# A change to a kernel

A Trainium2 kernel in Tile. Each change is traced through the code before it is run; then its result is given, and at the end why.

## The inputs

From the reference program:

~~~python
D_MODEL = 1024
BATCH = 1
SEQ = 1024
DEPTH = 2
DEC_BATCH = 8
DEC_SEQ = 8
PAST_LEN = 512
PAGE_SIZE = 128
N_META = 16
N_A_LAYERS = DEPTH // 2
N_B_LAYERS = DEPTH - N_A_LAYERS
H_A = 8
DK_A = D_MODEL // (2 * H_A)
DV_A = D_MODEL // H_A
CHUNK_A = 64
GATE_CAP = 15.0
H_B = 16
DH_B = D_MODEL // H_B
Q_BLOCK = 128
D_FF = -(-8 * D_MODEL // (3 * 256)) * 256
EPS = 1e-6
kernel_name = 'fox_mlstm_yoco_step'
_drawn_inputs = setup_inputs
def setup_inputs(seed: int = 0) -> dict:
    key = jax.random.key(seed)
    ks = jax.random.split(key, 32)
    f32 = jnp.float32
    n_pages = PAST_LEN // PAGE_SIZE
    n_phys = (DEC_BATCH * n_pages * 5) // 4
    HK, HV, HD = H_A * DK_A, H_A * DV_A, H_B * DH_B
    def nrm(k, shape, scale=1.0):
        return jax.random.normal(k, shape, f32) * scale
    def gain(k, shape):
        return 1.0 + 0.05 * jax.random.normal(k, shape, f32)
    page_table = jax.random.permutation(ks[8], n_phys)[:DEC_BATCH * n_pages].reshape(DEC_BATCH, n_pages).astype(jnp.int32)
    return {
        'x_prompt': nrm(ks[0], (BATCH, SEQ, D_MODEL)),
        'x_sample': nrm(ks[1], (DEC_BATCH, DEC_SEQ, D_MODEL)),
        'state_C': nrm(ks[2], (N_A_LAYERS, DEC_BATCH, H_A, DK_A, DV_A), 0.5),
        'state_n': nrm(ks[3], (N_A_LAYERS, DEC_BATCH, H_A, DK_A), 0.5),
        'state_m': nrm(ks[4], (N_A_LAYERS, DEC_BATCH, H_A)),
        'cache_k': nrm(ks[5], (n_phys, PAGE_SIZE, H_B, DH_B)),
        'cache_v': nrm(ks[6], (n_phys, PAGE_SIZE, H_B, DH_B)),
        'cache_logf': jax.nn.log_sigmoid(3.0 + nrm(ks[7], (n_phys, PAGE_SIZE, H_B))),
        'page_table': page_table,
        'meta_tokens': nrm(ks[9], (N_META, D_MODEL)),
        'norm_a': gain(ks[10], (N_A_LAYERS, D_MODEL)),
        'w_in_a': nrm(ks[11], (N_A_LAYERS, D_MODEL, 2 * HK + 2 * HV + 2 * H_A), D_MODEL ** -0.5),
        'b_ig_a': nrm(ks[12], (N_A_LAYERS, H_A), 0.5),
        'b_fg_a': 3.0 + nrm(ks[13], (N_A_LAYERS, H_A), 0.5),
        'mh_norm_a': gain(ks[14], (N_A_LAYERS, H_A, DV_A)),
        'w_out_a': nrm(ks[15], (N_A_LAYERS, HV, D_MODEL), HV ** -0.5),
        'norm_kv': gain(ks[16], (D_MODEL,)),
        'w_kvf': nrm(ks[17], (D_MODEL, 2 * HD + H_B), D_MODEL ** -0.5),
        'b_fg_b': 3.0 + nrm(ks[18], (H_B,), 0.5),
        'k_norm_b': gain(ks[19], (DH_B,)),
        'norm_b': gain(ks[20], (N_B_LAYERS, D_MODEL)),
        'w_qo_b': nrm(ks[21], (N_B_LAYERS, D_MODEL, HD + D_MODEL), D_MODEL ** -0.5),
        'q_norm_b': gain(ks[22], (N_B_LAYERS, DH_B)),
        'w_out_b': nrm(ks[23], (N_B_LAYERS, HD, D_MODEL), HD ** -0.5),
        'norm_ffn': gain(ks[24], (DEPTH, D_MODEL)),
        'w_gate_up': nrm(ks[25], (DEPTH, D_MODEL, 2 * D_FF), D_MODEL ** -0.5),
        'w_down': nrm(ks[26], (DEPTH, D_FF, D_MODEL), D_FF ** -0.5),
        'norm_final': gain(ks[27], (D_MODEL,)),
    }
def setup_inputs(seed=0):
    import zlib
    import numpy as np
    out = dict(_drawn_inputs(seed))
    spreads = {}
    factors = {'cache_logf': 2.945, 'norm_b': 8.0, 'q_norm_b': 8.0}
    for name, (base, spread) in spreads.items():
        noise = np.random.default_rng([zlib.crc32(name.encode()), seed]).standard_normal(out[name].shape)
        drawn = base * np.exp(spread * noise) if base else spread * noise
        out[name] = __import__('jax').numpy.asarray(drawn.astype(out[name].dtype))
    for name, factor in factors.items():
        out[name] = (out[name] * factor).astype(out[name].dtype)
    return out
~~~

## The kernel

This version passes the check below. Parts that the changes do not touch are left out, as marked.

~~~python
from contextlib import ExitStack
import concourse.bass as bass
import concourse.tile as tile
from concourse import mybir
from concourse.masks import make_identity
F32 = mybir.dt.float32
F32R = mybir.dt.float32r
I32 = mybir.dt.int32
AF = mybir.ActivationFunctionType
ALU = mybir.AluOpType
AX = mybir.AxisListType
PSUM = bass.MemoryType.PSUM
DRAM = bass.MemoryType.DRAM
P = 128
D = 1024
KT = D // P
NB, NQ = 8, 8
NS = NB * NQ
NM = 16
SEQ = 1024
T0 = NS + NM
T = T0 + SEQ
NP = NM + SEQ
TT = [(0, T0)] + [(T0 + P * i, T0 + P * (i + 1)) for i in range(SEQ // P)]
NT = len(TT)
GRP = [(0, 1, 2), (3, 4, 5), (6, 7, 8)]
TS = [(TT[g[0]][0], TT[g[-1]][1]) for g in GRP]
SL = max(b - a for a, b in TS)
HA, DK, DV = 8, 64, 128
HB, DH = 16, 64
DFF = 2816
NF = DFF // P
PAGE, NPG = 128, 4
# ... lines 34 to 39 left out
LOW = (7, 8, 9, 6)
# ... lines 41 to 47 left out
PURE = (15, 2, 11, 0)
class PairWeights:
    def __init__(self, net, w, slots, H):
        self.net, self.w, self.H, self.slots = net, w, H, slots
        self.both = [(slots[2 + g], slots[LOW[g]]) for g in range(4)]
        self.at = {r: (g, i) for g, b in enumerate(BLOCKS) for i, r in enumerate(b)}
    def raw(self, x, f, k, n=1):
        at, o = (self.slots[f], 0) if x < 2 else (self.H[x % 2], f * KT * P)
# ... lines 56 to 79 left out
    def sums(self, x, part=slice(None)):
# ... lines 81 to 89 left out
    def split(self, x, g):
        runs = []
# ... lines 92 to 97 left out
        for r, n, _ in runs:
            src = self.source(x, r, n)
# ... lines 100 to 102 left out
class Mix:
    def __init__(self, net, H, g, pp):
        self.net, self.nc, self.H, self.g, self.pp = net, net.nc, H, g, pp
# ... lines 106 to 108 left out
    def add(self, o, a, b, pool=False):
# ... lines 110 to 112 left out
    def cast(self, r, src, sign=1.0):
# ... lines 114 to 117 left out
    def rest(self, r, src, sign=1.0):
        hi, lo = self.X[r]
# ... lines 120 to 127 left out
        ps = self.pp.tile([P, 512], F32, name=net.uid("nps"), tag="n")
# ... lines 129 to 142 left out
        self.nc.scalar.activation(y, y, AF.Copy, scale=self.net.gain[:, self.g + m : self.g + m + 1])
# ... lines 144 to 203 left out
class Net:
    def __init__(self, ctx, tc, I, O):
        self.ctx, self.tc, self.nc, self.I, self.O = ctx, tc, tc.nc, I, O
        self.n = 0
    def pool(self, name, bufs=1, **kw):
        if kw.get("space") is not DRAM:
            kw.setdefault("reuse_waits", "tile")
        return self.tc.tile_pool(name=name, bufs=bufs, **kw)
    def uid(self, s):
        self.n += 1
        return f"{s}_{self.n}"
    def mm3(self, ps, sh, sl, mh, ml, first, last):
        mm = self.nc.tensor.matmul
        mm(ps, sh, mh, start=first, stop=False)
        mm(ps, sh, ml, start=False, stop=False)
        mm(ps, sl, mh, start=False, stop=last)
    def consts(self):
        nc, I = self.nc, self.I
# ... lines 222 to 224 left out
        self.ident = c.tile([P, P], F32, name="ident")
# ... lines 226 to 247 left out
    def load_w(self, pieces, g=None, nk=KT, keep=None, later=None):
        nc = self.nc
        n = sum(p.shape[1] for p in pieces)
        new = lambda pool, nm, dt, bufs: pool.tile([P, max(nk * n, self.wmin)], dt, name=self.uid(nm), tag=nm, bufs=bufs)[
            :, : nk * n].rearrange("p (k n) -> p k n", k=nk)
        if self.slots:
            x = self.slot
            cut = lambda t: t[:, : nk * n].rearrange("p (k n) -> p k n", k=nk)
            raw = cut(self.slots[x % 2])
            self.slot += 1
        else:
            raw = new(self.wp, "wraw", F32, self.wbufs[0])
        if self.slots and not keep:
            hi, lo = (cut(self.slots[y]) for y in (2 + x % 4, LOW[x % 4]))
        else:
            pool, bufs = (keep, 1) if keep else (self.wp, self.wbufs[1])
            hi, lo = (new(pool, nm, F32R, bufs) for nm in ("whi", "wlo"))
# ... lines 265 to 318 left out
    def tm_proj(self, pieces, g, pp, tag, bufs, evac, then=None, halves=None, only=None):
        n = sum(p.shape[1] for p in pieces)
        halves = halves or [self.tm_half(pieces, g, z) for z in range(2)]
        for i, (t0, t1) in enumerate(TT):
# ... lines 323 to 335 left out
        t0, t1 = TS[t]
# ... lines 337 to 345 left out
    def norm_x(self, H, t, g, sp, pp, inplace=False, psum=False):
        nc = self.nc
        t0, t1 = TS[t]
        n = t1 - t0
        ps = pp.tile([P, 512], F32, name=self.uid("nps"), tag="n")
# ... lines 351 to 378 left out
        nc, tc, I, O, ctx = self.nc, self.tc, self.I, self.O, self.ctx
# ... lines 380 to 410 left out
    def mlp(self, H, w, l, heads=None, cb=None, early=None):
# ... lines 412 to 414 left out
        self.sums = {}
# ... lines 416 to 418 left out
        with self.pool(self.uid("nsp")) as sp, self.pool(self.uid("npp"), bufs=2, space=PSUM) as pn:
# ... lines 420 to 447 left out
            with ExitStack() as c:
# ... lines 449 to 458 left out
                first = ExitStack()
                first.enter_context(self.tc.manual_schedule(engines={E.PE, E.SP, *([E.DVE] if heads else [])}))
                for m in range(len(ws), KT):
                    cut = lambda a: a[:, : KT * P].rearrange("p (k n) -> p k n", k=KT)
                    if cb:
                        raw = cut(slots[m % 3 - 1]) if m % 3 else wp.tile([P, KT, P], F32, name=self.uid("woraw"), tag="raw", bufs=1)
                    else:
                        raw = cut(slots[1 - m % 2])
# ... lines 467 to 575 left out
def load_x(self, sq, split):
    nc, I = self.nc, self.I
    with self.pool("lx", bufs=2) as lp, self.pool("lxp", bufs=2, space=PSUM) as pp:
# ... lines 579 to 609 left out
        for i, (t0, t1) in enumerate(TT):
# ... lines 611 to 619 left out
            hs = lp.tile([P, KT, P], F32, name="hs")
# ... lines 621 to 662 left out
def phase_a(self, vt):
    nc, I, O = self.nc, self.I, self.O
# ... lines 665 to 670 left out
    with ExitStack() as c3:
# ... lines 672 to 683 left out
        st = c3.enter_context(self.pool("stA", bufs=3))
# ... lines 685 to 706 left out
        pp = c3.enter_context(self.pool("ppA", bufs=2, space=PSUM))
# ... lines 708 to 800 left out
    nc, I = self.nc, self.I
# ... lines 802 to 814 left out
        on = sp.tile([P, PAST], F32, name="cso")
        ps = pp.tile([P, 512], F32, name="csps")
        for n in range(NPG):
            nc.tensor.transpose(ps[:, n * P : n * P + P], lp[:, n].rearrange("p b h -> p (b h)"), self.ident)
        nc.scalar.activation(lt, ps, AF.Copy, scale=-1.0)
# ... lines 820 to 825 left out
def rec_prep(self, kp, gates, rp, pp):
    nc, I, O = self.nc, self.I, self.O
    tm, den, ssq = self.fin
    if True:
# ... lines 830 to 871 left out
        if True:
# ... lines 873 to 878 left out
            e, w, li, lf, b, m = (rp.tile([HA, T], F32, name=s) for s in ("eA", "wA", "li", "lf", "bA", "mA"))
            for dst, src in ((li, gates[:, :, :8]), (lf, lf_)):
                yield
                for q in range(3):
                    ps = pp.tile([HA, 512], F32, name=self.uid("rps"), tag="r")
                    i0 = (0, 3, 6)[q]
                    base = TT[i0][0]
# ... lines 886 to 926 left out
            for i0, i1 in ((0, 1), (1, 5), (5, NT)):
                ps = pp.tile([P, 4, 104], F32, name=self.uid("tps"), tag="r")
                L = TT[i0][1] - TT[i0][0]
# ... lines 930 to 941 left out
    nc, I, O = self.nc, self.I, self.O
# ... lines 943 to 1028 left out
def last_state(self, C, nn, rp, pp):
# ... lines 1030 to 1032 left out
    ps = pp.tile([P, P], F32, name="nnp", tag="cps")
    nc.tensor.transpose(ps[:4, :], nn, self.ident)
# ... lines 1035 to 1038 left out
def chunk_load(self, i, rp, pp, kp, C, v, qkD, eD, wD, tm, eb=None):
    nc = self.nc
    t0, t1 = TT[i]
    L = t1 - t0
# ... lines 1043 to 1051 left out
    for o, src in loads if i else loads[1:]:
        q.dma_start(o, src)
# ... lines 1054 to 1057 left out
def first_load(self, R, sp):
    nc, I = self.nc, self.I
# ... lines 1060 to 1064 left out
    n0 = R["n0"] = sp.tile([32, 2, DK], F32, name="n0")
# ... lines 1066 to 1068 left out
    for j in range(4):
        nc.gpsimd.dma_start(n0[j * 8 : j * 8 + 8], I["state_n"][0, 2 * j : 2 * j + 2].rearrange("a h k -> h a k"))
@_add(Net)
def first_sums(self, R, pp):
    nc = self.nc
    ps = pp.tile([P, 512], F32, name="n0p", tag="sps")
    nc.tensor.transpose(ps[:, :32], R["n0"].rearrange("p a k -> p (a k)"), self.ident[:32, :32])
    nc.vector.tensor_copy(R["C0"][:, :, :, DV], ps[:, :32].rearrange("p (j h) -> p j h", h=HA))
@_add(Net)
def chunk_decay(self, i, R, tm, mask):
    nc = self.nc
    L = TT[i][1] - TT[i][0]
# ... lines 1081 to 1086 left out
def chunk_scores(self, i, R, rp, pp, kp, C, v, qkD, eD, wD, tm, f):
    nc = self.nc
    L = TT[i][1] - TT[i][0]
    qk, eb, qw = R["qk"], R["eb"], R["qw"]
    sps = [pp.tile([P, 4, P], F32, name=f"sps{i}{g}", tag="sps") for g in range(2)]
    for j in range(4):
        for g in range(2):
            r = slice(g * 64, g * 64 + 64)
# ... lines 1095 to 1099 left out
    for j in range(4):
        nc.tensor.transpose(kps[:L, j, :], qk[:, 4 + j, :L], self.ident)
# ... lines 1102 to 1117 left out
def chunk_state(self, i, R, pp, kp, C, v, qkD, eD, wD, tm, wcP, f):
    nc = self.nc
    Cn, Cw = C[i % 2], C[2]
    s = slice(NS, T0) if i == 0 else slice(0, P)
    for z in range(2):
        js = slice(2 * z, 2 * z + 2)
        ps = pp.tile([P, 2, DV + 1], F32, name=f"cp{i}{z}", tag="cps")
# ... lines 1125 to 1136 left out
def chunk_out(self, i, R, rp, pp, kp, C, v, qkD, eD, wD, tm, den, ssq, f, sp=None, exp=None):
    nc = self.nc
    L = TT[i][1] - TT[i][0]
    Cp = C[(i + 1) % 2]
    at, qw = R["eb"], R["qw"]
    W = 96
    nps = []
    def done(ps, g, hs):
        hx = slice(hs[0], hs[0] + 3, 2)
        nc.vector.tensor_copy(den[:L, i, hx], ps[:L, :, DV])
        if i == 0:
            y = R["y"][g]
            nc.scalar.copy(y[:L], ps[:L, :, :DV])
            nps.append((y, hx))
        else:
            nc.scalar.copy(v(i)[:L, hx, :DV], ps[:L, :, :DV])
    new = lambda g: pp.tile([P, 2, DV + 1], F32, name=f"nps{i}{g}", tag="nps")
    if i == 0:
        for g, hs in enumerate(((0, 2), (4, 6), (1, 3), (5, 7))):
            f(4 if g else 8)
            ps = new(g)
            for x, h in enumerate(hs):
# ... lines 1159 to 1161 left out
                for a in range(2):
                    rr = slice(a * 64, a * 64 + 64)
# ... lines 1164 to 1167 left out
                for j in range(4):
                    nc.tensor.matmul(o, qm[:, j * T0 : (j + 1) * T0], R["C0"][:, j, h, :], start=False, stop=(j == 3))
            done(ps, g, hs)
    else:
        for z in range(2):
# ... lines 1173 to 1175 left out
            ps = [new(2 * z + a) for a in range(2)]
# ... lines 1177 to 1180 left out
            for x in range(2):
                for a in range(2):
                    r = slice(a * 64, a * 64 + 64)
# ... lines 1184 to 1195 left out
def squares(self, i, rp, v, ssq, junk=None):
    L = TT[i][1] - TT[i][0]
# ... lines 1198 to 1202 left out
def first_states(self, R, sp, pp, v, wcS, bm, f):
# ... lines 1204 to 1217 left out
    L = T0
# ... lines 1219 to 1228 left out
    ps = pp.tile([P, P], F32, name="nnp", tag="cps")
    nc.tensor.transpose(ps[:32, :], nn, self.ident)
# ... lines 1231 to 1236 left out
def norm_heads(self, t, v, rp):
    nc = self.nc
    tm, den, ssq = self.fin
    g = slice(3 * t, 3 * t + 3)
# ... lines 1241 to 1249 left out
    nc.scalar.activation(f, f, AF.Sqrt, scale=1.0 / DV, bias=self.eps)
# ... lines 1251 to 1253 left out
    def part(x, i):
        L = TT[i][1] - TT[i][0]
# ... lines 1256 to 1258 left out
    parts = [lambda x=x, i=i: part(x, i) for x, i in enumerate(GRP[t])]
    if t == 2:
        self.late = parts
        yield
    for p in parts:
# ... lines 1264 to 1266 left out
def gate_head(self, t, h, v, og, pp, tag):
    nc = self.nc
    yh, yl = self.X[t] if h else self.new_x(t)
    g0, g1 = TS[t]
    n = g1 - g0
    ps = pp.tile([P, 512], F32, name=self.uid("ghps"), tag=tag)
    for i in GRP[t]:
        t0, t1 = TT[i]
        nc.tensor.transpose(ps[:, t0 - g0 : t1 - g0], v(i)[: t1 - t0, h, :DV], self.ident[: t1 - t0, : t1 - t0])
# ... lines 1276 to 1280 left out
def ffn(self, H, flat, l, weights, order, mix, small, each, after, end, early=None):
    nc, I = self.nc, self.I
# ... lines 1283 to 1285 left out
    size = [b - a for a, b in TS]
    hT = [self.dram.tile([P, NF, n], F32, name=f"hT{l}_{t}") for t, n in enumerate(size)]
    with self.pool(f"ffn{l}") as fp, self.pool(f"ffnp{l}", space=PSUM) as pp:
        Tx = {x: tuple(fp.tile([P, 4, SL], F32R, name=f"T{l}_{x}{s}") for s in "hl") for x in (2, 1, 4)}
        cg = ExitStack()
        gp = cg.enter_context(self.pool(f"gu{l}"))
        more = [tuple(gp.tile([P, 2, SL], F32R, name=f"U{l}_{r}{s}") for s in "hl") for r in (9, 6)]
        weights.both.append(tuple(gp.tile([P, 4 * P], F32R, name=f"wl{l}{s}") for s in "hl"))
        fs0 = gp.tile([P, SL], F32, name=f"fs{l}")
        col = lambda h, o: flat[h][:, o : o + SL]
        fs = {"s1": (self.ns[:, 0], col(2, 4 * SL)), "c15": (col(0, 6 * SL), col(2, 5 * SL)),
              "s2": (self.ns[:, 1], col(2, 6 * SL)), "e": (fs0, col(2, 7 * SL)), "t4": (col(1, 6 * SL), self.nr),
              "v2": (col(1, 7 * SL), col(0, 7 * SL))}
        turn = {"s2": "v2", "v2": "e", "e": "t4", "t4": "s2"}
        bank = lambda nm, tag: pp.tile([P, 512], F32, name=self.uid(nm), tag=tag, bufs=2 if tag == "f" else 4)
        tt = nc.vector.tensor_tensor
        add = lambda o, i, j: tt(out=o, in0=i, in1=j, op=ALU.add)
        sub = lambda o, i, j: tt(out=o, in0=i, in1=j, op=ALU.subtract)
        keep = {}
        class Unit:
            def __init__(u, x):
                u.odd, u.f, u.b, u.c = x % 2, x // 2 * 2, {}, {}
                u.at = {}
                for c in fs:
                    o = c
                    for _ in range(0 if u.odd else x // 2 % 4):
# ... lines 1312 to 1325 stand in the diff
                    u.c[c] = u.at[c]
                nc.scalar.copy(u.c[c][:, :n], u.b[b][:, :n])
            def mark(u, c, f, i, j, n=SL):
                g = lambda z: (u.b[z] if isinstance(z, int) else u.c[z])[:, :n]
                if c not in u.c:
                    u.c[c] = u.at[c]
                f(u.c[c][:, :n], g(i), g(j))
            def out(u, c, i, t):
                o, n = u.c[c], size[t]
                if u.odd:
                    tt(out=o[:, :n], in0=o[:, :n], in1=keep[t, i][:, :n], op=ALU.mult)
# ... lines 1337 to 1340 left out
            def steps(u, v):
                z = size[0]
                u.p(17, 0)
                u.copy("s1", 0)
                if v:
                    v.p(19, 0)
                u.p(15, 2)
                u.copy("c15", 2, z)
                u.p(18, 0)
                u.copy("s2", 0)
                if v:
                    v.p(14, 2)
                u.p(10, 2)
# ... lines 1354 to 1360 stand in the diff
                    v.out("s2", 0, 1)
                    v.p(3, 2)
                    v.mark("e", sub, 2, "e")
                    v.out("e", 0, 2)
                u.p(9, 0)
                u.copy("t4", 0)
                u.p(2, 1)
                u.copy("v2", 1, z)
                u.mark("t4", add, "t4", "v2", z)
                u.p(13, 2)
                yield
                u.p(12, 0)
                u.mark("s1", sub, 0, "s1")
                u.p(5, 1)
                u.p(16, 1)
                u.mark("s1", add, 1, "s1")
                u.out("s1", 1, 1)
                u.p(1, 0)
                u.mark("v2", add, 0, "v2", z)
                u.p(4, 3)
                u.mark("v2", sub, 2, "v2", z)
# ... lines 1382 to 1384 left out
                u.mark("t4", sub, 3, "t4")
                u.p(11, 0)
                u.mark("c15", add, 0, "c15", z)
                u.out("t4", 1, 2)
                u.p(0, 2)
                u.mark("c15", sub, 2, "c15", z)
                u.out("c15", 0, 0)
                yield
            def tail(u):
# ... lines 1394 to 1397 left out
                u.mark("s2", sub, 0, "s2")
                u.out("s2", 0, 1)
                u.p(3, 2)
                u.mark("e", sub, 2, "e")
                u.out("e", 0, 2)
                yield
        cut = lambda ts, n: [tuple(y.rearrange("p k n -> p (k n)")[:, i * 2 * SL : i * 2 * SL + 2 * SL] for y in ts)
# ... lines 1405 to 1408 left out
        hseq = [i for i, (t, z, c) in enumerate(seq) if z == 0 or (t, c) == (2, 0)]
        hraw, hpart, wraw, wpart = {}, {}, {}, {}
        def h_load(j):
            if j < len(hseq):
                t, z, c = seq[hseq[j]]
                n = size[t]
                y, o = ((flat[0], 0), (flat[0], 2 * SL), (flat[2], 0), (flat[2], 2 * SL))[j] if j < 4 else (
# ... lines 1416 to 1418 left out
        def h_split(j):
            if j < len(hseq):
                t, z, c = seq[hseq[j]]
                x0, x1, x2 = (cut(self.X[y], n) for y, n in ((0, 3), (1, 4), (2, 4)))
                a = [y for x in (2, 1, 4) for y in cut(Tx[x], 2)] + x2
                y = a[2] if z else [x0 + x1 + a[:4], a[4:] + x1 + a[:1], a[1:] + a[:1] + a[1:2]][t][c]
                hpart[t, c] = tuple(p[:, : 2 * size[t]].rearrange("p (k n) -> p k n", k=2) for p in y)
# ... lines 1426 to 1443 left out
        def direct(x, t):
            n, ends = size[t], []
            for f in range(2):
# ... lines 1447 to 1452 left out
                def evict(b=b, o=spare[t][f][:, :n], f=f):
                    if x:
                        g = o
                        if t == 2:
                            g = (self.nr, col(0, 7 * SL))[f]
# ... lines 1458 to 1461 left out
                ends.append(evict)
# ... lines 1463 to 1465 left out
        pure = lambda k: y(k, 0)[:, :, : size[0]]
# ... lines 1467 to 1478 left out
        for i, k in enumerate(ks):
# ... lines 1480 to 1537 left out
        weights.sums(3, slice(0, 9))
        u = Unit(2)
        for g, _ in enumerate(u.steps(None)):
            if g == 0:
                weights.split(2, 3)
            if g == 1:
# ... lines 1544 to 1546 left out
                weights.sums(3, slice(9, None))
# ... lines 1548 to 1552 left out
            if g == 3:
                weights.split(3, 2)
                weights.sums(4, slice(0, 9))
        order.close()
        with fixed():
            v = u
            for x in range(3, NF - 1):
                u = Unit(x)
                for g, _ in enumerate(u.steps(v)):
# ... lines 1562 to 1565 left out
                    if g == 1:
                        weights.sums(x + 1, slice(9, None))
                        if x + 2 < NF:
                            weights.load(x + 2)
                    if g == 3 and x + 2 < NF:
                        weights.sums(x + 2, slice(0, 9))
                v = u
        with fixed(E.DVE, E.Activation):
# ... lines 1574 to 1578 left out
            for g, _ in enumerate(u.steps(v)):
# ... lines 1580 to 1587 left out
            for g, _ in enumerate(u.tail()):
# ... lines 1589 to 1605 left out
            for i, (t, z, c) in enumerate(seq):
                n = size[t]
# ... lines 1608 to 1610 left out
                for m in range(4):
# ... lines 1612 to 1614 left out
                    ms = slice(m * P, m * P + P)
                    for k in range(2):
                        self.mm3(o, wh[:, k, ms], wl[:, k, ms], ah[:, k], al[:, k], lead and k == 0, last and k == 1)
                    if last:
                        add(H[t][:, 4 * z + m], H[t][:, 4 * z + m], o)
                        pend.append(lambda t=t, m=4 * z + m: each(t, m))
# ... lines 1621 to 1623 left out
                if last and z and t < 2:
                    pend.append(lambda t=t: ends(t))
# ... lines 1626 to 1633 left out
                if i in (2, 16, 38):
                    y = (2, 16, 38).index(i)
                    nc.gpsimd.dma_start(H[y], self.hD[:, :, TS[y][0] : TS[y][1]])
# ... lines 1637 to 1641 left out
            if after:
                end(fp, pp, after(2))
# ... lines 1644 to 1653 left out
def final(self, H, flat, t, gr, sp, pools):
    nc, O = self.nc, self.O
    pp, pn = pools
    s0 = TS[t][0]
# ... lines 1658 to 1661 left out
    squares = [self.sums[t]] + ([self.nq[:, 1, : TS[t][1] - s0]] if t == 2 else [])
    tiles = [(x, i, TT[i][0], TT[i][1]) for x, i in enumerate(GRP[t])]
# ... lines 1664 to 1666 left out
    for x, i, t0, t1 in tiles:
        L = t1 - t0
        for g in range(2):
            d = t == 2 and x
            ps = pp.tile([P, 512], F32, name=self.uid("fin"), tag="d" if d else "f", bufs=4 if d else 2)
            for k in range(4):
                nc.tensor.transpose(ps[:L, k * P : k * P + P], H[t][:, 4 * g + k, t0 - s0 : t1 - s0], self.ident)
            turned.append(ps)
            if (x, g) == (0, 1):
                for y, _, a, b in tiles:
                    for z, sq in enumerate(squares):
                        nc.tensor.matmul(ss[: b - a, y : y + 1], sq[:, a - s0 : b - s0], self.ones[:, 0:1],
                                         start=z == 0, stop=z == len(squares) - 1)
                for L, y, yy in ((T0, 0, 1), (P, 1, 3)) if t == 0 else ((P, 0, 3),):
                    nc.scalar.activation(r[:L, y:yy], ss[:L, y:yy], AF.Sqrt, scale=1.0 / D, bias=self.eps[:L])
# ... lines 1682 to 1684 left out
            for xx, gg in (((0, 0), (0, 1)) if x == 0 else ((x, g),)):
                _, ii, a, b = tiles[xx]
                L = b - a
                gs = slice(gg * 512, gg * 512 + 512)
# ... lines 1689 to 1697 left out
def first_values(self, fp, pp, norm):
# ... lines 1699 to 1701 left out
    for t in range(3):
        vs = self.ny(f"vf{t}").rearrange("p k t -> p (k t)").rearrange("p (i d) -> p i d", i=3)
        for x, i in enumerate(GRP[t]):
            m = TT[i][1] - TT[i][0]
# ... lines 1706 to 1713 left out
        self.value_rows(vs, 3 * t, slice(0, 256))
@_add(Net)
def first_weights(self, z):
    if z == 0:
        self.vhalves = []
    self.vhalves.append(self.load_w([self.I["w_kvf"][z * 512 : (z + 1) * 512, D : D + 256]], G_KV + 4 * z, nk=4))
# ... lines 1720 to 1725 left out
def value_rows(self, t, i0, cs):
# ... lines 1727 to 1729 left out
    for po, so in ((flat(O["p_v"][0]), flat(O["s_v"].rearrange("b t h d -> (b t) h d"))), (self.vD, self.vsD)):
        if i0 == 0:
            self.nc.gpsimd.dma_start(so[:, cs], t[:NS, 0, :])
            self.nc.gpsimd.dma_start(po[:NM, cs], t[NS:T0, 0, :])
        a = max(i0, 1)
        self.nc.gpsimd.dma_start(po[NM + (a - 1) * P : NM + (i0 + n - 1) * P, cs].rearrange("(i p) d -> p i d", p=P),
                                 t[:, a - i0 :, :])
@_add(Net)
def phase_b(self, ys, w7, cb):
    nc, I, O = self.nc, self.I, self.O
# ... lines 1740 to 1742 left out
    self.kS = scr("kS", [8, P, T0])
    self.og2D = scr("og2D", [8, P, T])
    self.cD = scr("cD", [HB, NP])
    self.lfD = scr("lfD", [NS, HB])
    ck = ExitStack()
    sk = ck.enter_context(self.pool("spk"))
    with self.pool("fb", bufs=2) as fp, self.pool("fbp", bufs=2, space=PSUM) as pp:
        gn = fp.tile([P, DH], F32, name="gk", bufs=1)
        nc.scalar.dma_start(gn, I["k_norm_b"].partition_broadcast(P))
        gc = fp.tile([P, 2], F32, name="gqk", bufs=1)
# ... lines 1753 to 1756 left out
        lf = fp.tile([P, NT, HB], F32, name="lfB", bufs=1)
        nc.gpsimd.memset(lf, 0.0)
        def out_rows(t, po, so, cs):
            nc.gpsimd.dma_start(so[:, cs], t[:NS, 0, :])
            nc.gpsimd.dma_start(po[:NM, cs], t[NS:T0, 0, :])
            nc.gpsimd.dma_start(po[NM:, cs].rearrange("(i p) d -> p i d", p=P), t[:, 1:, :])
        flat = lambda a: a.rearrange("t h d -> t (h d)")
        for c in (3, 1, 2):
            vs = fp.tile([P, NT, 256], F32, name=f"vst{c}", tag="vst")
            def evac(i, m, ps):
                nc.scalar.copy(vs[:m, i, :], ps[:m, :256])
                if c == 3:
                    nc.scalar.copy(lf[:m, i, :], ps[:m, 256:272])
            self.tm_proj([wkv[:, D + 256 * c : D + 256 * c + (272 if c == 3 else 256)]], G_KV, pp, "b", 4, evac)
# ... lines 1771 to 1777 stand in the diff
                masks = self.sample_masks(sk)
                self.page = {}
                self.load_page(sk, 0)
        behind = []
        for w, g, gi, dst in ((wkv, G_KV, 0, self.kD), (wqo, G_B, 1, self.qD)):
            gcol = gc[:, gi : gi + 1]
            for c in range(4):
                raw = fp.tile([P, NT, 256], F32, name=self.uid("raw"), tag="raw")
                nc.gpsimd.memset(raw[NS:, 0, :], 0.0)
                ss = fp.tile([P, NT, 4], F32, name=self.uid("ss"), tag="ss")
                nc.gpsimd.memset(ss, 1.0)
                def evac(i, m, ps):
                    nc.scalar.copy(raw[:m, i, :], ps[:m, :256])
                    sq = fp.tile([P, 256], F32, name=self.uid("sqb"), tag="sqb")
                    nc.scalar.activation(sq[:m], ps[:m, :256], AF.Square)
# ... lines 1793 to 1818 stand in the diff
                        nc.gpsimd.tensor_tensor(out=v4, in0=v4, in1=gn.unsqueeze(1).broadcast_to([P, 12, DH]),
                                                op=ALU.mult)
                    if gi == 0 and q == 2:
                        out_rows(raw, flat(O["p_k"][0]), flat(O["s_k"].rearrange("b t h d -> (b t) h d")),
                                 slice(256 * c, 256 * c + 256))
                def then(q, raw=raw, ss=ss, turn=turn):
                    qs = slice(3 * q, 3 * q + 3)
                    nc.scalar.activation(ss[:, qs], ss[:, qs], AF.Sqrt, scale=1.0 / DH, bias=self.eps)
                    nc.vector.reciprocal(ss[:, qs], ss[:, qs])
                    v4 = raw[:, qs, :].rearrange("p i (h d) -> p (i h) d", d=DH)
                    nc.vector.tensor_tensor(out=v4, in0=v4, in1=ss[:, qs, :].rearrange(
                        "p i h -> p (i h)").unsqueeze(2).broadcast_to([P, 12, DH]), op=ALU.mult)
                    if behind:
                        behind.pop()()
                    behind.append(lambda: turn(q, v4))
# ... lines 1834 to 1836 left out
        n = TS[0][1]
        ps = pp.tile([P, 512], F32, name="og0ps", tag="b", bufs=4)
        self.fm_cols(ps[:, :n], *w0, 0)
        behind.pop()()
        for x in range(2):
            s = fp.tile([P, NT, 256], F32, name=f"og0s{x}", tag="vst").rearrange("p i d -> p (i d)")[:, 1900 : 1900 + n]
# ... lines 1843 to 1846 left out
    with self.pool("spp") as sp, self.pool("sp2", bufs=2) as s2, self.pool("gb", bufs=3) as fp, \
            self.pool("spps", bufs=2, space=PSUM) as pp:
        def gates():
            for m in range(7):
# ... lines 1851 to 1853 left out
                for t, (t0, t1) in enumerate(TS):
# ... lines 1855 to 1859 left out
                    for k in range(KT):
                        self.mm3(ps[:, :n], wh[:, k, :], wl[:, k, :], xh[:, k, :], xl[:, k, :], k == 0, k == KT - 1)
                        if k == KT - 1:
                            s = fp.tile([P, SL], F32, name=self.uid("ogb"), tag="ogb")
                            nc.scalar.activation(s[:, :n], ps[:, :n], AF.Sigmoid)
                            nc.gpsimd.dma_start(self.og2D[m, :, t0:t1], s[:, :n])
                        yield
        with self.tc.manual_schedule(engines={mybir.EngineType.PE}):
            self.attend_sample(sk, sp, s2, pp, cq, ncn, masks, ys, gates())
    ck.close()
    cb.close()
# ... lines 1871 to 1879 stand in the diff
        self.log_sigmoid(fp, lf, [P, NT, HB], "B")
        nc.gpsimd.dma_start(O["s_logf"].rearrange("b t h -> (b t) h"), lf[:NS, 0, :])
        nc.gpsimd.dma_start(self.lfD, lf[:NS, 0, :])
        nc.gpsimd.dma_start(O["p_logf"][0, :NM], lf[NS:T0, 0, :])
        nc.gpsimd.dma_start(O["p_logf"][0, NM:].rearrange("(i p) h -> p i h", p=P), lf[:, 1:, :])
# ... lines 1885 to 1891 stand in the diff
                nc.tensor.transpose(ps[:, t0 - g0 : t1 - g0], lf[: t1 - t0, i, :], self.ident[: t1 - t0, : t1 - t0])
            nc.scalar.activation(lt[:, g0:g1], ps[:, : g1 - g0], AF.Copy, scale=-1.0)
        on = fp.tile([HB, NP], F32, name="onB")
        nc.gpsimd.memset(on, 1.0)
        cn = fp.tile([HB, NP], F32, name="cnB")
# ... lines 1897 to 1903 stand in the diff
    yield
@_add(Net)
def softmax_rows(self, pool, s, n, mx, cq, tag, bufs=3, divide=True):
    nc = self.nc
    L = s.shape[0]
    nb = pool.tile([P, 3], F32, name=self.uid("nb"), tag=f"nb{tag}", bufs=bufs)[:L]
    nc.vector.scalar_tensor_tensor(out=nb[:, 0:1], in0=mx, scalar=cq, in1=cq, op0=ALU.subtract, op1=ALU.subtract,
                                   reverse0=True)
    nc.scalar.activation(s[:, :n], s[:, :n], AF.Exp, bias=nb[:, 0:1], accum_out=nb[:, 1:2])
    nc.vector.reciprocal(nb[:, 2:3], nb[:, 1:2])
    if not divide:
        return nb[:, 2:3]
    nc.gpsimd.tensor_tensor(out=s[:, :n], in0=s[:, :n], in1=nb[:, 2:3].broadcast_to([L, n]), op=ALU.mult)
@_add(Net)
def sample_prep(self, sp):
    nc, I, O = self.nc, self.I, self.O
    ln = sp.tile([P, NQ], F32, name="csn")
    for b in range(NB):
        nc.gpsimd.dma_start(ln[b * HB : (b + 1) * HB, :], self.lfD[b * NQ : (b + 1) * NQ, :].rearrange("t h -> h t"))
    nc.vector.tensor_scalar_mul(ln, ln, -1.0)
    on = sp.tile([P, NQ], F32, name="cson")
# ... lines 1925 to 1939 left out
    qi = sp.tile([P, HB, NQ], F32, name="qi", tag="rm")
# ... lines 1941 to 1945 left out
def row_mask(self, tmp, out, n):
    nc = self.nc
    for h in range(P // n):
        x = tmp[:, h, :]
        nc.gpsimd.memset(x, 0.0)
        nc.gpsimd.affine_select(out=x, in_=x, compare_op=ALU.is_ge, fill=NEG, base=-n * h, pattern=[[-1, n]],
                                channel_multiplier=1)
        nc.gpsimd.affine_select(out=x, in_=x, compare_op=ALU.is_ge, fill=NEG, base=n * h + n - 1, pattern=[[0, n]],
# ... lines 1954 to 1956 left out
def sample_masks(self, sp):
# ... lines 1958 to 1960 left out
    for c in range(4):
        x = dm[32 * c : 32 * c + 32]
        nc.gpsimd.affine_select(out=x, in_=x, compare_op=ALU.is_ge, fill=0.0, base=0, pattern=[[-8, 4], [0, DH]],
                                channel_multiplier=1)
        nc.gpsimd.affine_select(out=x, in_=x, compare_op=ALU.is_ge, fill=0.0, base=7, pattern=[[8, 4], [0, DH]],
                                channel_multiplier=-1)
    m16 = sp.tile([P, NM], F32, name="m16")
    mi = sp.tile([P, P // NM, NM], F32, name="mi", tag="rm")
    self.row_mask(mi, m16, NM)
    qb = []
    for z in range(2):
        q = sp.tile([P, 8, 32], F32, name=f"qb{z}")
        nc.gpsimd.memset(q, 0.0)
        qb.append(q)
    return dm, m16, qb
@_add(Net)
def load_page(self, sk, b, part=range(NPG)):
    if part[0] == 0:
        self.page[b] = []
    for n in part:
# ... lines 1981 to 1983 left out
        self.page[b].append(p)
@_add(Net)
def attend_sample(self, sk, sp, s2, pp, cq, ncn, masks, Y, fill):
    nc, I, O = self.nc, self.I, self.O
# ... lines 1988 to 1990 left out
    kt = sp.tile([P, 8, T0], F32, name="ktS")
# ... lines 1992 to 1998 left out
    def load_v(b, n, vp):
# ... lines 2000 to 2002 left out
        vp.append(p)
# ... lines 2004 to 2006 left out
    def load(b):
# ... lines 2008 to 2015 left out
        for z in range(2):
            r = slice(z * 64, z * 64 + 64)
# ... lines 2018 to 2021 left out
    def turn(b, n):
        R = rows[b]
        kT = R["kT", n] = early.pop(0) if early else s2.tile([P, 8, PAGE], F32, name=f"kT{b}{n}", tag="kT")
        for g in range(2):
            pk = pp.tile([P, 4, P], F32, name=f"ktp{b}{n}{g}", tag="kt")
            for j in range(4):
                nc.tensor.transpose(pk[:, j, :], R["kp"][n][:, (4 * g + j) * P : (4 * g + j + 1) * P], self.ident)
# ... lines 2029 to 2032 left out
            R["ps"] = pp.tile([P, PAST], F32, name=f"sps{b}", tag="s", bufs=1)
        for u in range(2):
            for c in range(4):
                nc.tensor.matmul(R["ps"][32 * c : 32 * c + 32, n * PAGE : (n + 1) * PAGE], R["Q"][:, 2 * c + u, :],
                                 R["kT", n][:, 2 * c + u, :], start=(u == 0), stop=(u == 1))
    def new_keys(b):
# ... lines 2039 to 2046 left out
        nc.vector.tensor_tensor_reduce(out=s[:, :PAST], in0=R["ps"], in1=R["nck"], scale=1.0, scalar=NEG, op0=ALU.add,
                                       op1=ALU.max, accum_out=mx[:, 0:1])
        nc.vector.tensor_tensor_reduce(out=s[:, PAST:], in0=pn[:, :NS], in1=ncn[:, b, :], scale=1.0,
                                       scalar=mx[:, 0:1], op0=ALU.add, op1=ALU.max, accum_out=mx[:, 1:2])
        R["r"] = self.softmax_rows(s2, s, NK, mx[:, 1:2], cq[:, b : b + 1], "S", 2, divide=False)
    def turn_p(b):
# ... lines 2053 to 2055 left out
        ps = pp.tile([P, 4, P], F32, name=f"ptp{b}", tag="kt")
        for n in range(NPG):
            nc.tensor.transpose(ps[:, n, :], s[:, n * P : n * P + P], self.ident)
        nc.scalar.copy(pt[:, :4, :], ps)
        nc.tensor.transpose(pn[:NS, 64 : 64 + P], s[:, PAST:], self.ident)
        nc.vector.tensor_copy(pt[:NS, 4, :], pn[:NS, 64 : 64 + P])
    def product(b):
# ... lines 2063 to 2065 left out
        for n in range(NPG + 1):
            for c in range(4):
                src, m = (R["vp"][n], P) if n < NPG else (vn, NS)
                nc.tensor.matmul(po[32 * c : 32 * c + 32, :256], pt[:m, n, 32 * c : 32 * c + 32],
                                 src[:, 256 * c : 256 * c + 256], start=(n == 0), stop=(n == NPG))
# ... lines 2071 to 2075 left out
    def out(b):
        po = rows[b]["po"]
        bs = slice(b * NQ, (b + 1) * NQ)
        nc.tensor.transpose(po[:DH, 256 : 256 + P], rows[b]["o1"], self.ident)
# ... lines 2080 to 2127 left out
    vm = sp.tile([NM, D], F32, name="vmS", tag="vnS")
    nc.sync.dma_start(vm, self.vD[:NM])
    for g in range(2):
        nm = sp.tile([P, NM], F32, name=f"nm{g}")
        cm = sp.tile([P, 1], F32, name=f"cm{g}")
        for h in range(8):
            hh = 8 * g + h
            nc.sync.dma_start(nm[h * NM : (h + 1) * NM], self.cD[hh, :NM].partition_broadcast(NM))
            nc.sync.dma_start(cm[h * NM : (h + 1) * NM], self.cD[hh, :NM].unsqueeze(1))
# ... lines 2137 to 2139 left out
        for j in range(4):
            for z in range(2):
                r = slice(z * 64, z * 64 + 64)
                nc.vector.tensor_copy(Q[r, j, (2 * j + z) * NM : (2 * j + z + 1) * NM], qt[r, 4 * g + j, NS:])
        pn = pp.tile([P, 512], F32, name=f"mps{g}", tag="sn", bufs=1)
        for j in range(4):
            nc.tensor.matmul(pn[:, :NM], Q[:, j, :], kt[:, 4 * g + j, NS:], start=(j == 0), stop=(j == 3))
        s = s2.tile([P, NM], F32, name=f"sM{g}", tag="sM")
        mx = s2.tile([P, 2], F32, name=f"mxM{g}", tag="mx")
        nc.vector.tensor_tensor_reduce(out=s, in0=pn[:, :NM], in1=nm, scale=1.0, scalar=NEG, op0=ALU.add,
                                       op1=ALU.max, accum_out=mx[:, 0:1])
        f(6)
        self.softmax_rows(s2, s, NM, mx[:, 0:1], cm, "S", 2)
        nc.tensor.transpose(pn[:NM, 64 : 64 + P], s, self.ident)
        pt = s2.tile([NM, P], F32, name=f"ptM{g}", tag="ptM")
        nc.vector.tensor_copy(pt, pn[:NM, 64 : 64 + P])
# ... lines 2156 to 2160 left out
        for z in range(2):
            r = slice(z * 64, z * 64 + 64)
            nc.vector.tensor_copy(Y[r, 4 * g : 4 * g + 4, NS:T0], po[r, :, z * NM : z * NM + NM])
# ... lines 2164 to 2170 left out
def attend_prompt(self, ys, slots, both, w):
    nc, tc = self.nc, self.tc
    with self.pool("ap", bufs=1) as sp, self.pool("ap2", bufs=2) as s2, self.pool("app", bufs=2, space=PSUM) as pp:
        mask = sp.tile([P, P], F32, name="mneg")
        nc.gpsimd.memset(mask, 0.0)
        nc.gpsimd.affine_select(out=mask, in_=mask, compare_op=ALU.is_ge, fill=NEG, base=0, pattern=[[-1, P]],
# ... lines 2177 to 2181 left out
        def last_gate():
            for t, (t0, t1) in enumerate(TS):
# ... lines 2184 to 2193 left out
        def first_tile():
            og0 = w7f[1][:, : KT * T0].rearrange("p (k n) -> p k n", k=KT)
            nc.sync.dma_start(og0, self.og2D[:, :, :T0].rearrange("m p t -> p m t"))
            yield
            nc.vector.tensor_tensor(out=ys, in0=ys, in1=og0, op=ALU.mult)
            self.split(ys, self.X[0][0][:, :, :T0], self.X[0][1][:, :, :T0])
# ... lines 2200 to 2207 left out
        def load_k(hp, e):
            kq = first.pop(hp, None) or place_k(hp)
            ncb = firstc.pop(hp) if hp in firstc else place_c(hp)
            for x, (t, d) in enumerate(zip(kq, (self.qD[0], self.kD[0], self.kD[1], self.qD[1]))):
# ... lines 2212 to 2215 left out
        def load_v(hp, e):
            cs = slice(hp * P, hp * P + P)
# ... lines 2218 to 2220 left out
            e.dma_start(vr[:NM, 8, :], self.vD[8 * P :, cs])
            og = {}
            for g in QG:
                og[g] = firsto.pop() if firsto else s2.tile([P, 256], F32, name=f"og{hp}_{g}", tag="ogP", bufs=8)
                e.dma_start(og[g], self.og2D[hp, :, T0 + 256 * g : T0 + 256 * g + 256])
            vals[hp] = (vr, og)
        vals = {}
        more = {7: 72}
        row = lambda hp, qb, z: s2.tile([P, NM + P * qb + more.get(qb, 0)], F32, name=f"s{hp}_{qb}_{z}",
                                        tag=f"s{qb}")[:, : NM + P * qb]
        first, firstc, firsts = {}, {}, {}
# ... lines 2232 to 2234 left out
        first[1], firstc[1] = place_k(1), place_c(1)
# ... lines 2236 to 2239 left out
        smalls = {"sm": [P, 2, 2], "mx": [P, 2, 4], "nb": [P, 2], "r": [P, 2, 2]}
# ... lines 2241 to 2245 left out
        cut = lambda a: a[:, : KT * P].rearrange("p (k n) -> p k n", k=KT)
        ws = [(cut(slots[2 + m]), cut(slots[LOW[m]])) for m in range(2)]
# ... lines 2248 to 2262 left out
        def scores(hp, g):
# ... lines 2264 to 2269 left out
            for u in range(2):
# ... lines 2271 to 2281 left out
                for n in KSPLIT[qb]:
# ... lines 2283 to 2287 left out
                    parts = [(0, n)] if at + n < nk else [(0, n - P), (n - P, n)]
                    spread, scale = between.pop() if between else (None, None)
# ... lines 2290 to 2302 left out
                    if at == nk:
                        nb = firstm.pop("nb", None)
                        if nb is None:
                            nb = s2.tile([P, 2], F32, name=f"nb{hp}_{qb}", tag="nb", bufs=4)
# ... lines 2307 to 2311 left out
        def exps(n):
            for _ in range(n):
                _, _, ss, u, nb, sm = todo_exp.pop(0)
# ... lines 2315 to 2317 left out
        def units(hp, g):
# ... lines 2319 to 2324 left out
            for j0 in range(0, nf, 2):
# ... lines 2326 to 2362 left out
                def scale(hold=hold):
# ... lines 2364 to 2488 left out
    arrays, I, O = {}, {}, {}
# ... lines 2490 to 2492 left out
        I[name] = nc.dram_tensor(f"in_{name}", a.shape, _mybir.dt.from_np(a.dtype), kind="ExternalInput").ap()
# ... lines 2494 to 2499 left out
~~~

## The check

Each version is built for the chip and then run in the instruction-level simulator with its race detector on. The run must end, and the outputs must be finite and agree with the reference within bounds. A version can fail by a data race, a semaphore race, a deadlock, NaN or inf, wrong values, a read of memory that it has not written, or a refusal by the build. The simulator fills memory that was never written with NaN and refuses most reads of bytes that still belong to an earlier tile. Tile gives a tile its slot at its first write; tiles of one tag take their slots in the order in which the code first writes them, while other ready work may be reordered; a deadlock over slots is found when the kernel is built.

## Change 1, to the kernel above

~~~diff
--- before.py
+++ after.py
@@ -1312,14 +1312,14 @@
                         o = turn.get(o, o)
                     u.at[c] = fs[o][x % 2]
             def p(u, r, b):
-                n = size[0] if r in PURE else SL
+                n = size[0] if r in PURE or r == 10 else SL
                 new = b not in u.b
                 if new:
                     u.b[b] = bank(f"m{b}", "f" if b in (1, 3) else "d")
                 w, x = weights.part(r), mix.X[r]
                 for k in range(2):
                     for i, (p, q) in enumerate(((0, 0), (0, 1), (1, 0))):
-                        nc.tensor.matmul(u.b[b][:, :n], w[p][:, k], x[q][:, k], start=new and k == i == 0,
+                        nc.tensor.matmul(u.b[b][:, :n], w[p][:, k], x[q][:, k, :n], start=new and k == i == 0,
                                          stop=k == 1 and i == 2, skip_group_check=True)
             def copy(u, c, b, n=SL):
                 if c not in u.c:
@@ -1354,7 +1354,7 @@
                 yield
                 u.p(8, 0)
                 u.copy("e", 0)
-                u.mark("e", add, 2, "e")
+                u.mark("e", add, 2, "e", z)
                 if v:
                     v.p(6, 0)
                     v.mark("s2", sub, 0, "s2")
@@ -1771,7 +1771,7 @@
             cs = slice(256 * c, 256 * c + 256)
             self.value_rows(vs, 0, cs)
             if c == 3:
-                forget = self.forget(lf)
+                forget = self.forget(lf, pp)
             next(forget, None)
             if c == 3:
                 cq, ncn = self.sample_prep(sk)
@@ -1793,26 +1793,47 @@
                     nc.vector.tensor_reduce(out=ss[:m, i, :], in_=sq[:m].rearrange("p (h d) -> p h d", d=DH),
                                             op=ALU.add, axis=AX.X)
                 def turn(q, v4, c=c, raw=raw, gi=gi, gcol=gcol, dst=dst):
+                    g0, g1 = TS[q]
+                    ps = pp.tile([P, 4, 512], F32, name=self.uid("btp"), tag="bt", bufs=1)
+                    flat4 = ps.rearrange("p b n -> p (b n)")
+                    whole = [i for i in GRP[q] if TT[i][1] - TT[i][0] == P]
+                    nb = len(whole)
+                    step, base = (256, 0) if nb == 2 else (168, 24)
+                    wide = flat4[:, base : base + 4 * nb * step].rearrange("p (m c) -> p m c", c=step)
+                    for hp in range(2):
+                        hs = slice(hp * P, hp * P + P)
+                        if q == 0:
+                            nc.tensor.transpose(ps[:, hp, P : P + T0], raw[:T0, 0, hs], self.ident[:T0, :T0])
+                        for x in range(nb):
+                            for b in range(4):
+                                y = (x + b // 2) % 2 if nb == 2 else x
+                                m = b * nb + y
+                                z = m % 4
+                                r = slice(32 * z, 32 * z + 32)
+                                o = base + m * step + hp * 32
+                                nc.tensor.transpose(flat4[:, o : o + 32], raw[r, whole[m // 4], hs], self.ident[r, r])
                     for hp in range(2):
                         f = 2 * c + hp
-                        ps = pp.tile([P, 512], F32, name=self.uid("btp"), tag="bt")
-                        g0, g1 = TS[q]
-                        n = g1 - g0
-                        for i in GRP[q]:
-                            t0, t1 = TT[i]
-                            nc.tensor.transpose(ps[:, t0 - g0 : t1 - g0], raw[: t1 - t0, i, hp * P : hp * P + P],
-                                                self.ident[: t1 - t0, : t1 - t0])
+                        first = ps[:, hp, P : P + T0]
+                        n0 = NM if q == 0 else 0
+                        n = n0 + nb * P
+                        cut = lambda a: a[:, n0:n].rearrange("p (m c) -> p m c", c=32)
+                        src = wide[:, :, hp * 32 : hp * 32 + 32]
                         hi = fp.tile([P, SL], F32R, name=self.uid("bhi"), tag="bhi")
                         lo = fp.tile([P, SL], F32R, name=self.uid("blo"), tag="blo")
-                        nc.scalar.activation(hi[:, :n], ps[:, :n], AF.Copy, scale=gcol)
-                        nc.vector.scalar_tensor_tensor(out=lo[:, :n], in0=ps[:, :n], scalar=gcol,
-                                                       in1=hi[:, :n].bitcast(F32), op0=ALU.mult, op1=ALU.subtract)
-                        o = max(NS - g0, 0)
+                        parts = [(src, cut(hi), cut(lo))]
+                        if q == 0:
+                            parts.append((first[:, NS:], hi[:, :NM], lo[:, :NM]))
+                        for x, h, l in parts:
+                            nc.scalar.activation(h, x, AF.Copy, scale=gcol)
+                            nc.vector.scalar_tensor_tensor(out=l, in0=x, scalar=gcol, in1=h.bitcast(F32),
+                                                           op0=ALU.mult, op1=ALU.subtract)
+                        o = max(g0 - NS, 0)
                         for z, x in enumerate((hi, lo)):
-                            nc.gpsimd.dma_start(dst[z][f, :, g0 + o - NS : g1 - NS], x[:, o:n].bitcast(F32))
+                            nc.gpsimd.dma_start(dst[z][f, :, o : g1 - NS], x[:, :n].bitcast(F32))
                         if q == 0:
                             st = ys[:, f] if gi else fp.tile([P, T0], F32, name=self.uid("bst"), tag="bst")
-                            nc.vector.tensor_scalar(out=st, in0=ps[:, :T0], scalar1=gcol, scalar2=None, op0=ALU.mult)
+                            nc.vector.tensor_scalar(out=st, in0=first, scalar1=gcol, scalar2=None, op0=ALU.mult)
                             if gi == 0:
                                 nc.gpsimd.dma_start(self.kS[f], st)
                     if gi == 0:
@@ -1871,9 +1892,9 @@
     self.wmin = 0
     self.slots = None
 @_add(Net)
-def forget(self, lf):
+def forget(self, lf, pp):
     nc, I, O = self.nc, self.I, self.O
-    with self.pool("fg") as fp, self.pool("fgp", bufs=1, space=PSUM) as pp:
+    with self.pool("fg") as fp:
         bf = fp.tile([P, HB], F32, name="bf")
         nc.scalar.dma_start(bf, I["b_fg_b"].partition_broadcast(P))
         nc.vector.tensor_tensor(out=lf, in0=lf, in1=bf.unsqueeze(1).broadcast_to([P, NT, HB]), op=ALU.add)
@@ -1885,7 +1906,7 @@
         yield
         lt = fp.tile([HB, T], F32, name="ltB")
         for q in range(3):
-            ps = pp.tile([HB, 512], F32, name=f"fgps{q}", tag="fg")
+            ps = pp.tile([P, 512], F32, name=f"fgps{q}", tag="b", bufs=4)[:HB]
             g0, g1 = TS[q]
             for i in GRP[q]:
                 t0, t1 = TT[i]
@@ -1897,7 +1918,7 @@
         nc.vector.tensor_tensor_scan(cn, on, lt[:, NS:], 0.0, ALU.mult, ALU.add)
         nc.gpsimd.dma_start(self.cD, cn)
         yield
-        ps = pp.tile([P, 8, HB], F32, name="fgcq", tag="fg")
+        ps = pp.tile([P, 512], F32, name="fgcq", tag="b", bufs=4)[:, : 8 * HB].rearrange("p (i h) -> p i h", h=HB)
         for i in range(8):
             nc.tensor.transpose(ps[:, i, :], cn[:, NM + i * P : NM + (i + 1) * P], self.ident[:HB, :HB])
         nc.vector.tensor_copy(self.cqP, ps)
~~~

### Trace

1. The hunks, in order.
- `Unit.p`: product 10 runs at width `size[0]`, and every product's moving operand is cut to `:n`.
- `steps`: `u.mark("e", add, 2, "e", z)` adds bank 2 over `z` columns only.
- `phase_b`: `forget` receives pool `fbp`.
- `turn`: one PSUM tile `[P, 4, 512]`, tag `bt`, `bufs=1`; full token tiles are transposed in 32-row pieces; evacuation reads `wide` and `first`; DMA offsets change.
- `forget`: pool `fgp` is removed; `fgps{q}` and `fgcq` move to tag `b`, `bufs=4`.

2. Sizes. `T0` = 80, `TS` = (0,336), (336,720), (720,1104), `size` = 336, 384, 384, `SL` = 384.

3. FFN widths. Bank 2 is new at `u.p(15, 2)` (width 336, `start` set), is read by `u.copy("c15", 2, z)`, then `u.p(10, 2)` accumulates on it.
- Before the change, product 10 added on columns 0 to 335 and overwrote 336 to 383, where the bits were clear. The `e` mark added all 384 columns.
- Now `e` columns 336 to 383 get no term from product 10, and the mark reads only the 336 written columns.
- The next printed write, `u.p(13, 2)`, has width 384. Columns 336 to 383 still have clear bits, so it overwrites there and accumulates elsewhere. `u.mark("v2", sub, 2, "v2", z)` reads 336 columns.
- Is product 10 zero or unused past column 336? `mix.X[10]` and lines 1382 to 1384 are left out, so this stays open as a possible wrong value.
- For `PURE` products, `x[q][:, k, :n]` has width 336, equal to the output width.

4. PSUM space in `fbp`. Before: `b` 4 banks, `bt` 2 banks, `fgp` 1 bank, total 7. After: `b` 4 banks and `bt` 4 × 512 × 4 B = 8 KiB = 4 banks, `fgp` gone. The total is 8 of 8 and fits. The printed `fbp` block shows no other tag.

5. `forget` on tag `b`.
- Loop `c in (3, 1, 2)`: `c=3` runs up to the first `yield`, `c=1` runs the three `fgps` tiles, and `c=2` runs `fgcq`. All fall inside the `fbp` block.
- Each tile is written by transposes and released by the following `activation` or `tensor_copy`, which needs no later `b` tile. No slot cycle arises.
- `fgcq` is 128 columns viewed as `[P, 8, 16]`, written in full by eight transposes before `tensor_copy(self.cqP, ps)`.

6. Placement of the pieces for `q=0`: `whole` = [1, 2], `nb` = 2, `step` = 256, `base` = 0, `o` = 256m + 32hp, bank = m // 2 = b.
- `x=0`: b = 0,1,2,3 gives y = 0,0,1,1, m = 0,2,5,7, z = 0,2,1,3, banks 0,1,2,3.
- `x=1`: y = 1,1,0,0, m = 1,3,4,6, z = 1,3,0,2, banks 0,1,2,3.
- All eight m are covered. Piece m holds rows 32(m%4) onward of tile `whole[m // 4]`, which is token order.
- `first` sits at columns 128 to 207 of bank `hp`. The pieces use columns 0 to 63 and 256 to 319, so the bytes are disjoint.

7. Placement for `q=1,2`: `nb` = 3, `step` = 168, `base` = 24, m = 3b + x, `o` = 24 + 168m + 32hp.
- Each m spans 64 columns over both `hp`. m=2: 360 to 423. m=3: 528. m=5: 864 to 927. m=6: 1032. m=8: 1368 to 1431. m=9: 1536. m=11: 1872 to 1935.
- No piece crosses a bank, and the bank is b. `wide` ends at 24 + 2016 = 2040, inside 2048.
- `x=0`: m = 0,3,6,9, z = 0,3,2,1. `x=1`: m = 1,4,7,10, z = 1,0,3,2. `x=2`: m = 2,5,8,11, z = 2,1,0,3.

8. Operand legality. `raw[r, ...]` and `self.ident[r, r]` both start at partition 32z, with 32 rows, and the output starts at partition 0 with 128 partitions by 32 columns. The Trainium skill, "TensorE: Matmul & The Clock Gate", requires the row position to match where both operands start, at 0, 32, 64 or 96. That holds. Each piece therefore runs in row tile z.

9. Evacuation and DMA.
- `q=0`: `n0` = 16, `n` = 272, `cut` gives `[P, 8, 32]`, matching `src`. `first[:, 64:]` fills `hi[:, :16]`. The DMA writes `dst` columns 0 to 271.
- `q=1`: `n` = 384, `o` = 272, end 656. `q=2`: 656 to 1040 = `NP`.
- Every byte read was written by a transpose, and each DVE op has a single PSUM tensor input.
- The ACT and DVE reads of `ps` are cross-engine accesses that Tile orders by bank. With `bufs=1` the next `turn` waits for readers already traced, so the slot frees.
- Values and coverage are correct.

10. Do different row tiles write one bank of this single tile without an ordering?
- The Trainium skill, "PSUM — Partial Sum Buffer", states that different row tiles cannot access one bank at the same time, that software must synchronise them, and that such a pair raises the collision error. Tile gives two TensorE instructions queue order only.
- `q=0`, `hp=0`: bank 0 gets z=0 at position 1 of the loop and z=1 at position 5. Bank 1 gets z=2, then z=3; bank 2 gets z=1, then z=0; bank 3 gets z=3, then z=2.
- `q=1`: bank 0 gets z = 0, 1, 2 at positions 1, 5, 9.
- Every output covers all four quadrants, so each pair shares bank × quadrant.
- The 80-row `first` transpose into bank 0 is directly followed by the z=0 piece in bank 0. For `hp=1` it goes to bank 1 after the z=3 piece. Those pairs mix tilings in one bank.

11. Does the loop order close the hazard? The rotation keeps four consecutive pieces in four banks, so the spacing is deliberate.
- The test is whether a piece in the later write's own row tile lies between the two same-bank writes and forces the array to serialise.
- `q=0` issue order as (z, bank): (0,0), (2,1), (1,2), (3,3), (1,0), (3,1), (0,2), (2,3). The write (1,0) follows (1,2) in the same row tile, and (1,2) was issued after (0,0).
- The Trainium skill, "TensorE: Matmul & The Clock Gate", says matmuls start and end in program order. If (1,0) cannot begin before (1,2) has streamed, then (0,0) has ended too.
- The same pattern holds for (3,1) after (3,3), (0,2) after (0,0) and (1,0), and (2,3). For (0,2) against (1,2): between them lie z=3, 1, 3, with no z=0 piece; (1,0) shares the earlier write's row tile. For (2,3) against (3,3): between lie z = 1, 3, 0, and (3,1) shares the earlier write's tile.
- `q=1`: (0,0), (3,1), (2,2), (1,3), (1,0), (0,1), (3,2), (2,3), (2,0), (1,1), (0,2), (3,3). Each pair has a same-tile piece between in one of those two ways.
- This is an argument from pipeline timing. The Trainium skill does not say that an intervening same-tile matmul synchronises row tiles. No semaphore, drain or separate PSUM tile stands between the writes in the printed code.

12. Weighing.
- Space, slots, shapes and coverage close in steps 4 to 9, so the build is expected to accept the kernel.
- The open FFN value question of step 3 rests on unseen lines and would show only at the final comparison.
- The same-bank writes from different row tiles occur on every `turn`, first at key `c=0`, `q=0`, with queue order alone between them. The careful rotation leaves a real chance that the detector accepts them.
- The forecast is a PSUM bank conflict reported as a data race in `turn`.

Verdict before the run: it fails with a data race (chance of passing: 42 in 100).

### Result

The version failed with a data race.

~~~text
PsumBankConflict: PSUM bank conflict (core 0): PE WRITE(btp_618_13713) and the earlier PE WRITE(btp_618_13713) both use PSUM bank 4, partitions 0-31, and nothing orders them: the earlier instruction is PE instruction #8473 and engine PE is only synchronized with PE instructions through #8399. PSUM collision: two Tensor Engine matmuls from different row tiles (stationary operands at SBUF partitions 0 and 32, tiling mode 32x128) write the same PSUM bank quadrant (partitions 0-127 and 0-127) without ordering. The PE array runs different row tiles of one tiling mode concurrently; on trn2 this is NRT error 1004 (PSUM_COLLISION) at 4 or more fp32 columns per matmul and silently wrong sums at 1-2 columns.
Prior Instruction I-13715 :  PE Matmult out=[dt.float32@btp_618_13713_set:[[2048, 128], [1, 32]]] in=[dt.float32@ident_60_set:[[128, 32], [1, 32]], dt.float32@raw_604_13511_set+256:[[2304, 32], [1, 128]]] start_tensor_calc=True stop_tensor_calc=True is_transpose=True tile_size=(32, 128) tile_position=(0, 0) 
Current Instruction I-13719 :  PE Matmult out=[dt.float32@btp_618_13713_set+256:[[2048, 128], [1, 32]]] in=[dt.float32@ident_60_set+4128:[[128, 32], [1, 32]], dt.float32@raw_604_13511_set+73984:[[2304, 32], [1, 128]]] start_tensor_calc=True stop_tensor_calc=True is_transpose=True tile_size=(32, 128) tile_position=(32, 0) 
~~~

## Trying a fix

Step 10 found it: I-13715 (z=0) and I-13719 (z=1) are `q=0`, `hp=0` positions 1 and 5, both in `btp_618_13713`'s first bank, numbered 4. Bank must follow `z`, with `first` in bank 0; `bt` already uses the last four banks, so separate tiles cannot be added.

~~~diff
--- before.py
+++ after.py
@@ -1796,31 +1796,26 @@
                     g0, g1 = TS[q]
                     ps = pp.tile([P, 4, 512], F32, name=self.uid("btp"), tag="bt", bufs=1)
-                    flat4 = ps.rearrange("p b n -> p (b n)")
                     whole = [i for i in GRP[q] if TT[i][1] - TT[i][0] == P]
                     nb = len(whole)
-                    step, base = (256, 0) if nb == 2 else (168, 24)
-                    wide = flat4[:, base : base + 4 * nb * step].rearrange("p (m c) -> p m c", c=step)
                     for hp in range(2):
                         hs = slice(hp * P, hp * P + P)
                         if q == 0:
-                            nc.tensor.transpose(ps[:, hp, P : P + T0], raw[:T0, 0, hs], self.ident[:T0, :T0])
-                        for x in range(nb):
-                            for b in range(4):
-                                y = (x + b // 2) % 2 if nb == 2 else x
-                                m = b * nb + y
-                                z = m % 4
+                            o = P * (hp + 1)
+                            nc.tensor.transpose(ps[:, 0, o : o + T0], raw[:T0, 0, hs], self.ident[:T0, :T0])
+                        for x, i in enumerate(whole):
+                            for z in range(4):
                                 r = slice(32 * z, 32 * z + 32)
-                                o = base + m * step + hp * 32
-                                nc.tensor.transpose(flat4[:, o : o + 32], raw[r, whole[m // 4], hs], self.ident[r, r])
+                                o = 64 * x + 32 * hp
+                                nc.tensor.transpose(ps[:, z, o : o + 32], raw[r, i, hs], self.ident[r, r])
                     for hp in range(2):
                         f = 2 * c + hp
-                        first = ps[:, hp, P : P + T0]
+                        first = ps[:, 0, P * (hp + 1) : P * (hp + 1) + T0]
                         n0 = NM if q == 0 else 0
                         n = n0 + nb * P
-                        cut = lambda a: a[:, n0:n].rearrange("p (m c) -> p m c", c=32)
-                        src = wide[:, :, hp * 32 : hp * 32 + 32]
+                        cut = lambda a, x: a[:, n0 + x * P : n0 + x * P + P].rearrange("p (z c) -> p z c", c=32)
+                        src = lambda x: ps[:, :, 64 * x + 32 * hp : 64 * x + 32 * hp + 32]
                         hi = fp.tile([P, SL], F32R, name=self.uid("bhi"), tag="bhi")
                         lo = fp.tile([P, SL], F32R, name=self.uid("blo"), tag="blo")
-                        parts = [(src, cut(hi), cut(lo))]
+                        parts = [(src(x), cut(hi, x), cut(lo, x)) for x in range(nb)]
                         if q == 0:
                             parts.append((first[:, NS:], hi[:, :NM], lo[:, :NM]))
~~~

Each bank now receives 32-row pieces from one row tile only. Pieces use at most 192 columns; in `q=0` they end at 128, before the `first` ranges 128 to 207 and 256 to 335. The space stays at eight banks. Each evacuation reads `[P, 4, 32]` in token order. Risks are mixed tiling modes in bank 0, where the failed run accepted `first` followed by z=0, and step 3; the visible add and later subtract of bank 2 cancel product 10 in `e`. Chance of passing: 80 in 100.

The patched version passed the check.

The run confirms that the simulator accepts one row tile per bank; it was not run on a chip. The patch cures the fault: the 32-row pieces of two row tiles never share a bank. It gives up the single wide evacuation, now one per full tile, two or three. "Each evacuation reads `[P, 4, 32]`" is false: for `q=0`, `first` is read at 16 and 80 columns. The cancellation in `e` partly guesses at lines 1382 to 1384.

## Why change 1 failed

The deciding rule is in the Trainium skill, "PSUM — Partial Sum Buffer": different row tiles may not access one bank at once, and software must synchronise them. The kernel before the change was safe because every transpose into the `bt` tile started at partition 0.

A chip is exposed too: by that page, overlapping writes of 4 or more columns raise error 1004, and these have 32 (not run on a chip).

The trace in hindsight. Step 10 decided it.

Step 11 is false for `q=1`: "Each pair has a same-tile piece between". Between (3,1) and (0,1) lie z = 2, 1, 1; between (2,2) and (3,2) lie z = 1, 1, 0. For `q=0`, "The same pattern holds" is also false for (0,2) and (2,3): no piece of the later write's row tile lies between, as the step's own lists then show. Its timing argument is rejected by the message, since (1,2) lay between the reported pair.

Step 3 rested on left-out lines; the patched version keeps those FFN edits, so they pass the check. Step 4 rested partly on left-out lines; the build accepted it. Step 10's second suspicion is settled only in part: the patched version passes with both 80-row `first` transposes in bank 0, beside z=0 pieces, which also start at partition 0. Sharing a bank with pieces of another z, as bank 1 did, stays untested.

To carry over. When transposes or matmuls of one tiling mode run in different row tiles, as the 32-row pieces do here, list (row tile, PSUM bank) for every one and check that each bank × quadrant receives one row tile, or that a semaphore wait or an explicit drain separates the writers. Spacing in the TensorE queue does not order them.
